# A change to a kernel

A Trainium2 kernel in raw Bass. Each change is traced through the code before it is run; then its result is given, and at the end why.

## The inputs

From the reference program:

~~~python
D_MODEL = 1024
BATCH = 1
SEQ = 128
DEPTH = 1
DEC_BATCH = 1
DEC_SEQ = 512
PAST_LEN = 128
GRID_W = 64
D_MIX = D_MODEL
GLA_HEADS = 4
GLA_WIDTH = D_MIX // 2
GLA_DV = GLA_WIDTH // GLA_HEADS
GLA_DK = GLA_DV // 2
GLA_LOWRANK = 16
GLA_GATE_NORM = 16.0
GLA_CHUNK = 64
SGU_WIDTH = D_MIX - GLA_WIDTH
SGU_GROUPS = 4
SGU_CH = SGU_WIDTH // SGU_GROUPS
SGU_CHUNK = 128
N_EXPERTS = 16
EC_CAPACITY_FACTOR = 2
D_EXPERT = 2048
EPS = 1e-6
QK_W = GLA_HEADS * GLA_DK
OFF_Q = 0
OFF_K = OFF_Q + QK_W
OFF_V = OFF_K + QK_W
OFF_G = OFF_V + GLA_WIDTH
OFF_AF = OFF_G + GLA_WIDTH
OFF_AB = OFF_AF + GLA_LOWRANK
OFF_U = OFF_AB + GLA_LOWRANK
OFF_SV = OFF_U + SGU_WIDTH
D_IN = OFF_SV + SGU_WIDTH
kernel_name = "hybrid_gla_sgu_ecmoe_diffusion_step"
_drawn_inputs = setup_inputs
def setup_inputs(seed: int = 0) -> dict:
    key = jax.random.key(seed)
    ks = jax.random.split(key, 32)
    f32 = jnp.float32
    nrm = lambda i, shape, s: jax.random.normal(ks[i], shape, f32) * s
    st_shape = (DEC_BATCH, DEPTH, GLA_HEADS, GLA_DK, GLA_DV)
    return {
        "x_prompt": nrm(0, (BATCH, SEQ, D_MODEL), 1.0),
        "x_sample": nrm(1, (DEC_BATCH, DEC_SEQ, D_MODEL), 1.0),
        "state_gla_fwd": nrm(2, st_shape, 0.5),
        "state_gla_bwd": nrm(3, st_shape, 0.5),
        "c": nrm(4, (DEC_BATCH, D_MODEL), 1.0),
        "c_ctx": nrm(5, (D_MODEL,), 1.0),
        "ada_w": nrm(6, (DEPTH, D_MODEL, 6 * D_MODEL), 0.5 * D_MODEL ** -0.5),
        "ada_b": nrm(7, (DEPTH, 6 * D_MODEL), 0.02),
        "norm1_w": 1.0 + nrm(8, (DEPTH, D_MODEL), 0.02),
        "w_in": nrm(9, (DEPTH, D_MODEL, D_IN), D_MODEL ** -0.5),
        "gla_wa2_f": nrm(10, (DEPTH, GLA_LOWRANK, QK_W), GLA_LOWRANK ** -0.5),
        "gla_ba_f": nrm(11, (DEPTH, QK_W), 0.1),
        "gla_wa2_b": nrm(12, (DEPTH, GLA_LOWRANK, QK_W), GLA_LOWRANK ** -0.5),
        "gla_ba_b": nrm(13, (DEPTH, QK_W), 0.1),
        "gla_norm_w": 1.0 + nrm(14, (DEPTH, GLA_DV), 0.02),
        "sgu_norm_w": 1.0 + nrm(15, (DEPTH, SGU_WIDTH), 0.02),
        "sgu_ws": nrm(16, (DEPTH, SGU_GROUPS, SGU_CHUNK, SGU_CHUNK), SGU_CHUNK ** -0.5),
        "sgu_bs": 1.0 + nrm(17, (DEPTH, SGU_GROUPS, SGU_CHUNK), 0.02),
        "w_out": nrm(18, (DEPTH, D_MIX, D_MODEL), D_MIX ** -0.5),
        "norm2_w": 1.0 + nrm(19, (DEPTH, D_MODEL), 0.02),
        "router_w": nrm(20, (DEPTH, D_MODEL, N_EXPERTS), D_MODEL ** -0.5),
        "exp_w1": nrm(21, (DEPTH, N_EXPERTS, D_MODEL, D_EXPERT), D_MODEL ** -0.5),
        "exp_w3": nrm(22, (DEPTH, N_EXPERTS, D_MODEL, D_EXPERT), D_MODEL ** -0.5),
        "exp_w2": nrm(23, (DEPTH, N_EXPERTS, D_EXPERT, D_MODEL), D_EXPERT ** -0.5),
        "final_norm_w": 1.0 + nrm(24, (D_MODEL,), 0.02),
    }
def setup_inputs(seed=0):
    import zlib
    import numpy as np
    out = dict(_drawn_inputs(seed))
    spreads = {}
    factors = {'state_gla_fwd': 8.0,
     'state_gla_bwd': 8.0,
     'gla_norm_w': 8.0,
     'sgu_norm_w': 8.0,
     'sgu_bs': 8.0,
     'norm2_w': 8.0,
     'final_norm_w': 2.873}
    for name, (base, spread) in spreads.items():
        noise = np.random.default_rng([zlib.crc32(name.encode()), seed]).standard_normal(out[name].shape)
        drawn = base * np.exp(spread * noise) if base else spread * noise
        out[name] = __import__('jax').numpy.asarray(drawn.astype(out[name].dtype))
    for name, factor in factors.items():
        out[name] = (out[name] * factor).astype(out[name].dtype)
    return out
~~~

## The kernel

This version passes the check below. Parts that the changes do not touch are left out, as marked.

~~~python
from contextlib import ExitStack
import numpy as np
import concourse.bass as bass
from concourse import mybir
ALU = mybir.AluOpType
ACT = mybir.ActivationFunctionType
F32 = mybir.dt.float32
I32 = mybir.dt.int32
U32 = mybir.dt.uint32
AX_X = mybir.AxisListType.X
P = 128
D = 1024
KT = D // P
SAMPLE, PROMPT = 512, 128
TILES = (SAMPLE + PROMPT) // P
ST = SAMPLE // P
TOK = SAMPLE + PROMPT
HEADS, DK, DV = 4, 64, 128
# ... lines 19 to 22 left out
GATE_NORM = 16.0
GROUPS = 4
EXPERTS = 16
FE = 2048
CAP_S, CAP_P = 2 * SAMPLE // EXPERTS, 2 * PROMPT // EXPERTS
SLOTS = CAP_S + CAP_P
GRID_W = 64
EPS = 1e-6
# ... lines 31 to 42 stand in the diff
    same = (j // CH) == (i // CH)
    ident = np.eye(P, dtype=np.float32)
    fwd = (same & (j <= i)).astype(np.float32)
    bwd = (same & (j > i)).astype(np.float32)
    keep = np.broadcast_to((np.arange(TOK) % CH != 0).astype(np.float32), (P, TOK))
    table = np.concatenate([ident, fwd, bwd, keep], axis=1).astype(np.float32)
    nf = D // 4
    omega = (1.0 / (np.float32(10000.0) ** (np.arange(nf, dtype=np.float32) / np.float32(nf)))).astype(np.float32)
# ... lines 51 to 66 stand in the diff
    names += [("g", t) for t in range(TILES)] + [("adaT", 5), ("adaR", 6)]
    names += [("kd", t) for t in range(TILES)] + [("ds", n) for n in range(CHUNKS)]
    names += [("u", t) for t in range(TILES)]
    names += [(name, t) for t in range(2) for name in ("attF", "attB")] + [("g1", qd) for qd in range(4)]
    names += [("adaT", 6), ("adaR", 7)]
    names += [("sv", 0), ("sv", 1), ("mix", 0), ("o", 0)] + [(name, t - i) for t in range(2, TILES) for i, name in enumerate(("sv", "mix"))]
    names += [("adaT", 7), ("adaR", 8), ("adaR", 9), ("mix", ST)] + [("adaT", 8), ("adaT", 9), ("bias_two",), ("mT", 0, 0), ("mT", 0, 1), ("bias",)]
    for t in range(2, TILES + 1):
# ... lines 75 to 79 left out
        if t >= 3:
            names += [("hT", t - 3, 0), ("hT", t - 3, 1)]
        names += [("out", t - 2, 1)]
        if t >= 3:
            names += [("logit", t - 3)]
# ... lines 85 to 93 stand in the diff
        in_bank[bank] += 1
    return numbers, in_bank
JOB, TRUNK_IN_BANK = job_numbers()
ROLES = [["R1_0"], ["R3_0"], ["R1_1"], ["R3_1"], ["R1_2"], ["R3_2"], ["Y_A"], ["Y_B"]]
ROLE_BANK = {role: b for b, roles in enumerate(ROLES) for role in roles}
# ... lines 99 to 101 left out
OUT_ORDER = [ST] + list(range(ST))
PART = 32
PADDED = 3 * PART
PARTS = 3
# ... lines 106 to 112 stand in the diff
CHUNK_SLOT = [slot for c, slot in TRUNK_CHUNKS]
def loads_up_to(n):
    return CHUNK_SLOT[:n + 1].count(CHUNK_SLOT[n])
def chunk_before(slot, n):
    before = [i for i in range(n) if CHUNK_SLOT[i] == slot]
    return before[-1] if before else None
EXPERT_SLOT = [3, 4, 5, 0, 1, 2]
LOADS_BEFORE = [CHUNK_SLOT.count(s) for s in range(RING)]
EXPERT_LOADS = 12
def trunk_kernel(nc, x_prompt, x_sample, s0_f, s0_b, c, c_ctx, ada_w, ada_b, norm1_w, w_in, wa2_f, ba_f,
                 wa2_b, ba_b, gla_norm_w, sgu_norm_w, sgu_ws, sgu_bs, w_out, norm2_w, router_w, w1, w3, w2,
                 final_norm_w, table, pos_row, pos_col, y_prompt, y_sample, new_f, new_b):
    with ExitStack() as ctx:
        def sb(name, cols):
            return ctx.enter_context(nc.sbuf_tensor(name, [P, cols], F32))
        def sem(name):
            return ctx.enter_context(nc.semaphore(name))
        ring = sb("ring", RING * CHUNK_F)
        consts = sb("consts", 3 * P + TOK)
        ident = consts[:, 0:P]
# ... lines 133 to 135 left out
        vecs = sb("vecs", 96)
# ... lines 137 to 140 left out
        silu_c = sb("silu_c", PART * KT)[:].rearrange("p (k w) -> p k w", w=PART)
        mod = sb("mod", 96)[:].rearrange("p (k w) -> p k w", w=2)
        amp1 = sb("amp1", 2 * KT)[:].rearrange("p (k w) -> p k w", w=2)
# ... lines 144 to 149 left out
        hT = feat[:].rearrange("p (k n) -> p k n", k=KT)
        xn2 = feat[:].rearrange("p (t d) -> p t d", t=TILES)
        probs = sb("probs", TILES * EXPERTS)[:].rearrange("p (t e) -> p t e", t=TILES)
        stats = sb("stats", 160)
        logits = sb("logits", TILES * EXPERTS)[:].rearrange("p (t e) -> p t e", t=TILES)
        chunk_decay = sb("chunk_decay", HEADS * CHUNKS)[:].rearrange("p (h n) -> p h n", h=HEADS)
        up = TRUNK_RING * CHUNK_F
        q = ring[:, up:up + 2560].rearrange("p (h n) -> p h n", h=HEADS)
        k = ring[:, up + 2560:up + 5120].rearrange("p (h n) -> p h n", h=HEADS)
        v = ring[:, up + 5120:up + 7680].rearrange("p (t n) -> p t n", t=TILES)
        g = ring[:, up + 7680:up + 10240].rearrange("p (t n) -> p t n", t=TILES)
# ... lines 161 to 168 stand in the diff
        rem = both[:, 5120:7680]
        states = both[:, 0:5120].rearrange("p (n h e) -> p n h e", n=CHUNKS, h=HEADS)
        xn = both[:, 0:5120].rearrange("p (t d) -> p t d", t=TILES)
# ... lines 172 to 176 left out
        vec_rows = both[:, 9088:9216]
        ws = both[:, 9216:9728].rearrange("p (g n) -> p g n", g=GROUPS)
# ... lines 179 to 225 left out
        psum = ctx.enter_context(nc.psum_tensor("psum", [P, BANKS, 512], F32))
        xn2_dram = nc.dram_tensor("xn2_dram", [TOK, D], F32, kind="Internal").ap()
        acc_dram = nc.dram_tensor("acc_dram", [TOK, D], F32, kind="Internal").ap()
        psum_filled = [sem(f"psum_filled{b}") for b in range(BANKS)]
# ... lines 230 to 236 stand in the diff
        xe_zeroed = sem("xe_zeroed")
        h_turned = [sem(f"h_turned{part}") for part in range(PARTS)]
        mod_summed = sem("mod_summed")
# ... lines 240 to 259 left out
        vecs_loaded = sem("vecs_loaded")
        ws_loaded = sem("ws_loaded")
        x_loaded = [sem(f"x_loaded{t}") for t in range(TILES)]
# ... lines 263 to 276 left out
        silu_c_ready = sem("silu_c_ready")
        x_pos_ready = sem("x_pos_ready")
        x_squared = sem("x_squared")
        x_recip = sem("x_recip")
# ... lines 281 to 288 stand in the diff
        cum_ready = sem("cum_ready")
        rem_ready = sem("rem_ready")
        exp_cum = sem("exp_cum")
# ... lines 292 to 322 left out
        def bank(n):
            return psum[:, n % BANKS, :]
        def wait_filled(eng, n):
            eng.wait_ge(psum_filled[n % BANKS], n // BANKS + 1)
        def wait_stored(eng, n):
            eng.wait_ge(psum_stored[n % BANKS], n // BANKS + 1)
        def wait_bank_free(pe, n):
            if n >= BANKS:
                wait_stored(pe, n - BANKS)
        def filled(ins, n):
            ins.then_inc(psum_filled[n % BANKS], 1)
        def stored(ins, n):
            ins.then_inc(psum_stored[n % BANKS], 1)
# ... lines 336 to 347 left out
        def chunk(slot):
            return ring[:, slot * CHUNK_F:(slot + 1) * CHUNK_F]
        def wait_trunk_chunk(pe, n):
            slot = CHUNK_SLOT[n]
            if slot in EXTRA:
                pe.wait_ge(extra_loaded[slot], 16)
                return extra[slot].rearrange("p (k n) -> p k n", k=KT)
            pe.wait_ge(slot_loaded[slot], 16 * loads_up_to(n))
            return chunk(slot).rearrange("p (k n) -> p k n", k=KT)
        def wait_expert_chunk(pe, m, expert):
            slot = EXPERT_SLOT[m % RING]
            pe.wait_ge(slot_loaded[slot], 16 * (LOADS_BEFORE[slot] + m // RING + 1) + expert * (16 * EXPERT_LOADS // RING))
            return chunk(slot)
        def wait_trunk_chunk_read(sp, n):
            name, col = TRUNK_CHUNKS[n][0]
            if name == "ada":
                wait_filled(sp, JOB["adaR", col // 512])
# ... lines 365 to 368 left out
            else:
                wait_filled(sp, JOB["out", TILES - 1, col // 512])
# ... lines 371 to 383 left out
        ada_k = ada_w[0].rearrange("(k p) n -> p k n", p=P)
        in_k = w_in[0].rearrange("(k p) n -> p k n", p=P)
# ... lines 386 to 392 left out
        def _(sp):
            sp.dma_start(pos_c, pos_col).then_inc(pos_loaded, 16)
            sp.dma_start(pos_r, pos_row).then_inc(pos_loaded, 16)
# ... lines 396 to 416 stand in the diff
                    sp.wait_ge(qe_ready, 1)
                    sp.wait_ge(ke_ready, 1)
                    sp.dma_start(states[0:DK, 0, :, :], s0_f[0, 0].rearrange("h d e -> d h e"))\
# ... lines 420 to 426 left out
            def load_expert_chunk(m, expert):
                slot = EXPERT_SLOT[m % RING]
                if m < 8:
                    which, k2 = EXPERT_CHUNKS[m]
                    src = (w1, w3)[which][0, bass.ds(expert, 1)].rearrange("a (p k) n -> p (a k) n", p=P)[:, 2 * k2:2 * k2 + 2, :]
                    dst = chunk(slot).rearrange("p (k n) -> p k n", k=2)
                else:
                    src = w2[0, bass.ds(expert, 1)].rearrange("a (p k) n -> p (a k) n", p=P)[:, (m - 8) * 4:(m - 8) * 4 + 4, :]
                    dst = chunk(slot).rearrange("p (k n) -> p k n", k=4)
                sp.dma_start(dst, src).then_inc(slot_loaded[slot], 16)
            wait_filled(sp, JOB["o", TILES - 1])
            sp.wait_ge(o_ready, TILES)
            for m in range(RING):
                if m >= 3:
                    wait_trunk_chunk_read(sp, chunk_before(EXPERT_SLOT[m], len(TRUNK_CHUNKS)))
# ... lines 442 to 463 left out
            sp.wait_ge(last_saved, 32)
        @block.gpsimd
        def _(pool):
# ... lines 467 to 473 stand in the diff
                pool.dma_start(a_up[lo + LOWRANK:lo + 2 * LOWRANK, :, DK:P], wa2_b[0].rearrange("r (h n) -> r h n", n=DK))\
                    .then_inc(wa_loaded, 16)
            pool.dma_start(w_a, in_k[:, :, COL_A:COL_A + 2 * LOWRANK]).then_inc(wa_loaded, 16)
            pool.dma_start(router, router_w[0].rearrange("(p k) e -> p k e", k=KT)).then_inc(router_loaded, 16)
            for i, src in enumerate((norm2_w[0], ada_b[0, 128 * SHIFT2:128 * SHIFT2 + D], ada_b[0, 128 * SCALE2:128 * SCALE2 + D])):
                pool.dma_start(vecs2[:, i, :], src.rearrange("(p k) -> p k", k=KT)).then_inc(vecs2_loaded, 16)
            pool.dma_start(sgu_w, sgu_norm_w.to_broadcast([P, 512])).then_inc(sguw_loaded, 16)
            wait_filled(pool, JOB["adaR", 3])
            nc.gpsimd.memset(att, 0.0).then_inc(pool_zeroed, 1)
            pool.wait_ge(ident_loaded, 16)
            nc.gpsimd.tensor_scalar(twice_diag, ident, 1.0, None, ALU.add).then_inc(twice_diag_ready, 1)
# ... lines 485 to 510 left out
            pool.indirect_dma_start(out=xe_rows[0:CAP_S, :], out_offset=None, in_=xn2_dram[0:SAMPLE, :],
                                    in_offset=bass.IndirectOffsetOnAxis(ap=slot_first_s[0:CAP_S, 0:1], axis=0)).then_inc(gathered, 16)
            save_rows(ST)
            pool.dma_start(final_w, final_norm_w.rearrange("(a n) -> a n", a=1).to_broadcast([P, D])).then_inc(final_loaded, 16)
            pool.wait_ge(xn2_saved, 16 * TILES)
            pool.wait_ge(slots_ready, 2)
            pool.indirect_dma_start(out=xe_rows_p, out_offset=None, in_=xn2_dram,
                                    in_offset=bass.IndirectOffsetOnAxis(ap=slot_first_p[0:CAP_P, 0:1], axis=0)).then_inc(gathered_p, 16)
            gather(1)
            for expert in range(LAST):
# ... lines 521 to 525 left out
                pool.indirect_dma_start(out=acc_dram, out_offset=bass.IndirectOffsetOnAxis(ap=slot_tok[0:SLOTS, expert:expert + 1], axis=0),
                                        in_=y[0:SLOTS, :], in_offset=None, compute_op=ALU.add).then_inc(acc_saved, 16)
# ... lines 528 to 533 left out
            pool.indirect_dma_start(out=y_sample.rearrange("b n d -> (b n) d"),
                                    out_offset=bass.IndirectOffsetOnAxis(ap=slot_tok[0:CAP_S, LAST:EXPERTS], axis=0),
                                    in_=last_out[0:CAP_S, :], in_offset=None).then_inc(last_saved, 16)
            pool.wait_ge(last_moved, 1)
            pool.indirect_dma_start(out=y_prompt.rearrange("b n d -> (b n) d"),
                                    out_offset=bass.IndirectOffsetOnAxis(ap=slot_out_p[0:CAP_P, LAST:EXPERTS], axis=0),
                                    in_=last_out_p, in_offset=None).then_inc(last_saved, 16)
# ... lines 541 to 546 stand in the diff
                for i in range(2):
                    for gr in range(4):
                        kt = 4 * i + gr
                        mm = nc.tensor.matmul(bank(n)[gr * PART:(gr + 1) * PART, :], silu_c[:, kt, :], w[:, kt, :],
                                              start=(i == 0), stop=(i == 1))
                filled(mm, n)
            def ada_turn(c5):
                wait_stored(pe, JOB["adaR", c5])
                n = JOB["adaT", c5]
                wait_bank_free(pe, n)
                for j in range(4):
                    mm = nc.tensor.transpose(bank(n)[:, j * P:(j + 1) * P], ada_rows_of(c5)[:, j * P:(j + 1) * P], ident)
                filled(mm, n)
            def ada_turn_by_row(c5):
                wait_stored(pe, JOB["adaR", c5])
# ... lines 562 to 569 left out
            def project(name, col, tiles=range(TILES)):
                w = wait_trunk_chunk(pe, CHUNK_OF["in", col])
                for t in tiles:
                    n = JOB[name, t]
                    wait_bank_free(pe, n)
                    for kt in range(KT):
                        mm = nc.tensor.matmul(bank(n), hT[:, kt, t * P:(t + 1) * P], w[:, kt, :],
                                              start=(kt == 0), stop=(kt == KT - 1))
                    filled(mm, n)
# ... lines 579 to 647 stand in the diff
            pe.wait_ge(hp_act, 2)
            n = JOB["qkP",]
            wait_bank_free(pe, n)
            for m in range(4):
                for kt in range(KT):
                    mm = nc.tensor.matmul(bank(n)[:, m * P:(m + 1) * P], w[:, kt, m * P:(m + 1) * P], hT[:, kt, SAMPLE:TOK],
# ... lines 654 to 656 left out
            pe.wait_ge(ws_loaded, 16)
# ... lines 658 to 757 left out
            pe.wait_ge(mod_summed, 6)
# ... lines 759 to 775 left out
            def mix_turn(t):
                pe.wait_ge(o_ready, t + 1)
                pe.wait_ge(s_ready, t + 1)
                for half in range(2):
                    n = JOB["mT", t, half]
                    wait_bank_free(pe, n)
                    src = o_rows(t) if half == 0 else s[:, t, :]
# ... lines 783 to 785 left out
            def mix_out(t, half):
                wait_stored(pe, JOB["mT", t, 0])
                wait_stored(pe, JOB["mT", t, 1])
                w = wait_trunk_chunk(pe, CHUNK_OF["out", 512 * half])
# ... lines 790 to 805 left out
            def route(t):
# ... lines 807 to 809 left out
                wait_stored(pe, JOB["hT", t, 0])
                wait_stored(pe, JOB["hT", t, 1])
# ... lines 812 to 829 left out
            pe.wait_ge(mod_summed, 8)
# ... lines 831 to 862 left out
            pe.wait_ge(mod_summed, 11)
# ... lines 864 to 869 left out
            pe.wait_ge(mod_summed, 12)
# ... lines 871 to 905 left out
            def expert_products(expert, first=False, last=False):
                def up(which, part, kt, w):
# ... lines 908 to 983 left out
        def _(act):
            steps = [0]
            def link(ins):
                steps[0] += 1
                ins.then_inc(act_step, 1)
                act.wait_ge(act_step, steps[0])
            act.dma_start(ident, table[:, 0:P]).then_inc(ident_loaded, 16)
            for row, src in vec_sources:
# ... lines 992 to 998 stand in the diff
                    wait_filled(act, n)
                    if at == 10:
                        act.wait_ge(o_ready, 1)
                    elif at == 11:
                        wait_filled(act, JOB["adaT", 10])
# ... lines 1004 to 1052 stand in the diff
                for mm in ([m] if m < 4 else range(4)):
                    dst, scale = (q, DK ** -0.5) if mm < 2 else (k, 1.0)
                    for hh in range(2):
                        for half in range(2):
                            src = bank(n)[hh * DK:(hh + 1) * DK, :] if m < 4 else bank(n)[hh * DK:(hh + 1) * DK, mm * P:(mm + 1) * P]
# ... lines 1058 to 1068 left out
            nc.scalar.activation(rem, rem, ACT.Ln, bias=1.0).then_inc(z_ln, 1)
# ... lines 1070 to 1077 left out
            nc.scalar.activation(z, cum, ACT.Exp, scale=1.0 / GATE_NORM).then_inc(exp_cum, 1)
            act.wait_ge(rem_ready, 1)
            nc.scalar.activation(rem, rem, ACT.Exp, scale=1.0 / GATE_NORM).then_inc(exp_rem, 1)
            act.wait_ge(exp_cum, 1)
            nc.scalar.activation(cum, cum, ACT.Exp, scale=-1.0 / GATE_NORM).then_inc(exp_neg, 1)
            nc.scalar.activation(chunk_decay, stats[:, 40:80].rearrange("p (h n) -> p h n", h=HEADS), ACT.Exp,
                                 scale=1.0 / GATE_NORM).then_inc(decay_ready, 1)
# ... lines 1085 to 1095 left out
            for ck in range(CHUNKS):
                n = JOB["ds", ck]
                wait_filled(act, n)
                src = bank(n).rearrange("p (h e) -> p h e", h=HEADS)
# ... lines 1100 to 1113 left out
            def mix_store(t):
# ... lines 1115 to 1120 left out
                stored(nc.scalar.activation(mixT[:, t % 2, 0:4, :], bank(n).rearrange("p (k n) -> p k n", k=4), ACT.Identity,
                                            bias=0.0, scale=vecs[:, V_GLAW:V_GLAW + 1]), n)
# ... lines 1123 to 1125 left out
            def square(t):
                act.wait_ge(x1_ready, t + 1)
                nc.scalar.activation(xn2[:, t, :], x[:, t, :], ACT.Square, accum_out=stats[:, 96:97]).then_inc(x1_squared, 1)
            def scale_rows(t):
                act.wait_ge(x1_recip, t + 1)
                nc.scalar.activation(x1_scale[:, t:t + 1], stats[:, 97:98], ACT.Sqrt).then_inc(x1_rs, 1)
                act.wait_ge(x1_rs, t + 1)
                nc.scalar.activation(xn2[:, t, :], x[:, t, :], ACT.Copy, scale=x1_scale[:, t:t + 1]).then_inc(xn2_ready, 1)
            def o_store(t):
# ... lines 1135 to 1140 left out
                nc.scalar.activation(stats[:, 108:112], stats[:, 104:108], ACT.Sqrt).then_inc(o_rs, 1)
# ... lines 1142 to 1152 left out
            for t in range(TILES):
# ... lines 1154 to 1157 left out
                nc.scalar.activation(stats[:, 84:88], stats[:, 80:84], ACT.Sqrt).then_inc(sgu_rs, 1)
# ... lines 1159 to 1204 left out
            for i, t in enumerate(OUT_ORDER):
                act.wait_ge(acc_loaded[t], 16)
                nc.scalar.activation(y_out[:, t, :], x[:, t, :], ACT.Square, accum_out=stats[:, 130 + i:131 + i]).then_inc(y_squared, 1)
            act.wait_ge(y_recip, 1)
            nc.scalar.activation(stats[:, 140:140 + TILES], stats[:, 135:135 + TILES], ACT.Sqrt).then_inc(y_rs, 1)
            for half in range(2):
                act.wait_ge(last_half, half + 1)
                nc.scalar.activation(last_sq, last_rows[:, half * 512:half * 512 + 512], ACT.Square,
                                     accum_out=stats[0:SLOTS, 145 + half:146 + half]).then_inc(last_squared, 1)
                act.wait_ge(last_squared, half + 1)
            act.wait_ge(last_recip, 1)
            nc.scalar.activation(stats[0:SLOTS, 148:149], stats[0:SLOTS, 147:148], ACT.Sqrt).then_inc(last_rs, 1)
            act.wait_ge(last_scaled, 1)
            nc.scalar.copy(last_out_p, last_out[CAP_S:SLOTS, :]).then_inc(last_moved, 1)
        @block.vector
        def _(dve):
            steps = [0]
            def link(ins):
                steps[0] += 1
                ins.then_inc(vec_step, 1)
                dve.wait_ge(vec_step, steps[0])
            def mean_recip(out, sums, width, then, own=link):
                own(nc.vector.tensor_scalar(out, sums, 1.0 / width, EPS, ALU.mult, ALU.add))
                nc.vector.reciprocal(out, out).then_inc(then, 1)
            wait_filled(dve, JOB["posC",])
            for t in range(ST):
                dve.wait_ge(x_loaded[t], 16)
# ... lines 1232 to 1251 stand in the diff
                for c5 in range(first, end):
                    n = JOB["adaT", c5]
                    wait_filled(dve, n)
                    half = slice((c5 % 2) * (P // 2), (c5 % 2 + 1) * (P // 2))
                    base, i = (SHIFT2, 1) if c5 < 8 else (SCALE2, 2)
# ... lines 1257 to 1259 left out
                    nc.vector.memset(stats[:, 158:159], 0.0).then_inc(mod_summed, 1)
                dve.wait_ge(mod_summed, end)
            def store_mod(first, end, wait=True):
                for c5 in range(first, end):
                    n = JOB["adaT", c5]
                    wait_filled(dve, n)
                    dst = mod[:, 4 * c5:4 * c5 + 4, :]
                    quarters = bank(n).rearrange("p (j q c) -> p j c q", j=4, q=4)[:, :, 0:2, :]
                    stored(nc.vector.tensor_reduce(dst, quarters, AX_X, ALU.add), n)
                    wait_stored(dve, n)
                    nc.vector.tensor_tensor(dst, dst, vecs[:, V_ADAB + 4 * c5:V_ADAB + 4 * c5 + 4, None].to_broadcast([P, 4, 2]),
# ... lines 1271 to 1309 stand in the diff
                stored(nc.vector.tensor_copy(aT[:, lo:hi], bank(n)[:, 0:hi - lo]), n)
            z3 = z.rearrange("p (h n) -> p h n", h=HEADS)
            cum3 = cum.rearrange("p (h n) -> p h n", h=HEADS)
# ... lines 1313 to 1335 left out
            nc.vector.tensor_tensor(cum4[DK:P], cum4[DK:P], z4[DK:P], ALU.add).then_inc(cum_ready, 1)
# ... lines 1337 to 1342 left out
            nc.vector.tensor_tensor(q2, q2, z, ALU.mult).then_inc(qe_ready, 1)
            dve.wait_ge(exp_rem, 1)
            nc.vector.tensor_tensor(rem, k2, rem, ALU.mult).then_inc(kdT_ready, 1)
            dve.wait_ge(exp_neg, 1)
            dve.wait_ge(kdT_ready, 1)
            nc.vector.tensor_tensor(k2, k2, cum, ALU.mult).then_inc(ke_ready, 1)
            dve.wait_ge(ident_loaded, 16)
            nc.vector.tensor_reduce(sel, ident.rearrange("p (q c) -> p c q", q=4)[:, 0:2, :], AX_X, ALU.add).then_inc(sel_ready, 1)
# ... lines 1351 to 1380 left out
            def head_norm(t):
# ... lines 1382 to 1389 left out
                nc.vector.tensor_tensor(ot, ot, g[:, t, :], ALU.mult).then_inc(o_ready, 1)
# ... lines 1391 to 1481 left out
            def softmax(lo, hi):
# ... lines 1483 to 1486 left out
                nc.vector.tensor_tensor(part, part, top[:, :, None].to_broadcast([P, n, EXPERTS]), ALU.subtract).then_inc(max_ready, 1)
# ... lines 1488 to 1528 left out
            def modulate(src, half, own, parts=xe_parts):
                kt = slice(4 * half, 4 * half + 4)
                first, end = parts[0][0].start, parts[-1][0].stop
                src = src[:, 0:4 * (end - first)].rearrange("p (k n) -> p k n", k=4)
# ... lines 1533 to 1584 left out
            src = bank(n)[:, 0:KT * CAP_P].rearrange("p (k n) -> p k n", k=KT)
# ... lines 1586 to 1602 left out
            def add_last():
                nc.vector.tensor_tensor(last_rows[0:CAP_S, 512:D], last_rows[0:CAP_S, 512:D], y[0:CAP_S, 512:D], ALU.add).then_inc(last_half, 1)
# ... lines 1605 to 1699 left out
~~~

## The check

Each version is built for the chip and then run in the instruction-level simulator with its race detector on. The run must end, and the outputs must be finite and agree with the reference within bounds. A version can fail by a data race, a semaphore race, a deadlock, NaN or inf, wrong values, a read of memory that it has not written, or a refusal by the build. The simulator fills memory that was never written with NaN and refuses most reads of bytes that still belong to an earlier tile. The race detector takes semaphore waits and drains, with what follows from them, as order. Queue order serves between TensorE's matmuls and transposes, except in the row-tile case below; on another engine it does not order a compute instruction's write after an earlier compute instruction's read, whatever the distance. It also counts as data races, when nothing orders them, two engines on one PSUM bank and 32-partition quadrant, reads included; two matmuls from different row tiles of one tiling mode into one bank and quadrant; and two Pool instructions in which different Q7 cores both read or both write the same 16 partitions, the cores being counted from each operand's start partition. A wait on an engine's compute instruction covers its earlier compute instructions. Most reads of SBUF or PSUM bytes last written under another tensor's name are refused, padding included.

## Change 1, to the kernel above

~~~diff
--- before.py
+++ after.py
@@ -31,12 +31,15 @@
 LAST = EXPERTS - 1
 COL_QK, COL_V, COL_G, COL_A, COL_U, COL_SV = 0, 512, 1024, 1536, 1568, 2080
 BANKS = 8
-ADA_ORDER = [0, 2, 1, 3] + list(range(4, 12))
+ADA_ORDER = list(range(12))
+PAIRS = KT // 2
 CHUNK_F = 4096
 RING = 6
 TRUNK_RING = 3
 V_ADAB, V_C, V_CCTX, V_N1, V_BS, V_BA, V_GLAW, V_ROWS = 0, 48, 56, 64, 72, 76, 80, 81
-SHIFT1, SCALE1, GATE1, SHIFT2, SCALE2, GATE2 = 0, 8, 16, 24, 32, 40
+GATE1, SHIFT2, SCALE2, GATE2 = 16, 24, 32, 40
+def shift1(kt):
+    return 4 * (kt // 2) + kt % 2
 def shape_constants():
     j = np.arange(P)[:, None]
     i = np.arange(P)[None, :]
@@ -51,16 +54,19 @@
     def emb(n):
         a = np.arange(n, dtype=np.float32)[:, None] * omega[None, :]
         return np.concatenate([np.sin(a), np.cos(a)], axis=-1).astype(np.float32)
-    return table, emb(SAMPLE // GRID_W), emb(GRID_W)
-FIRST_KT, LATE_KT = (0, 1, 2, 3), (4, 5, 6, 7)
+    token = np.arange(SAMPLE)[None, :]
+    row_of = (token // GRID_W == np.arange(SAMPLE // GRID_W)[:, None]).astype(np.float32)
+    col_of = (token[:, 0:P] % GRID_W == np.arange(GRID_W)[:, None]).astype(np.float32)
+    return table, np.concatenate([emb(SAMPLE // GRID_W), row_of], axis=1), np.concatenate([emb(GRID_W), col_of], axis=1)
+FRONT = {("posC",): 4, ("posR", 0): 5, ("posR", 1): 6, ("vec",): 1, ("posR", 2): 7, ("posR", 3): 0, ("xT", 0): 2, ("xT", 1): 3,
+         ("adaR", 0): 1, ("xT", 2): 4, ("xT", 3): 5, ("adaT", 0): 6, ("xTp", 0): 7, ("xTp", 1): 0, ("qkS", 0): 1, ("qkS", 1): 2,
+         ("qkS", 2): 0, ("qkS", 3): 3, ("adaR", 1): 6, ("adaT", 1): 7, ("xT", 4): 4, ("xT", 5): 5, ("adaR", 2): 6, ("adaT", 2): 7,
+         ("xT", 6): 4, ("xT", 7): 5, ("adaR", 3): 6, ("adaT", 3): 7}
 PLACED = {("out", ST, 0): 0, ("out", ST, 1): 1, ("pS",): 2, ("adaR", 11): 3, ("g2", 0): 4, ("g2", 2): 5, ("slotsS",): 7,
           ("adaT", 11): 6, ("g2", 1): 2, ("g2", 3): 3, ("XS", 0): 4, ("XS", 1): 7, ("hT", ST, 0): 5,
           ("hT", ST, 1): 6, ("logit", ST): 4, ("pP",): 7, ("slots",): 5, ("XP",): 6}
 def job_numbers():
-    names = [("posC",)] + [("posR", t) for t in range(ST)] + [("vec",)]
-    names += [("adaR", 0)] + [("xT", k) for k in LATE_KT] + [("xTp", h) for h in range(2)]
-    names += [("adaR", 2), ("adaT", 0)] + [("xT", k) for k in FIRST_KT] + [("adaT", 2)]
-    names += [("qkS", m) for m in range(4)] + [("adaR", 1), ("adaT", 1), ("adaR", 3), ("adaT", 3)]
+    names = list(FRONT)
     names += [("qkP",), ("adaR", 4), ("wsT",)]
     names += [("aS",), ("aP",)] + [("zS", h) for h in range(HEADS)] + [("zP",)]
     names += [("v", t) for t in range(TILES)] + [("adaT", 4), ("adaR", 5)]
@@ -85,9 +91,9 @@
     names += [("hT", ST - 1, 0), ("hT", ST - 1, 1), ("adaR", 11), ("logit", ST - 1), ("pS",), ("out", ST, 0), ("out", ST, 1)]
     names += [("g2", 0), ("g2", 2), ("slotsS",), ("adaT", 11), ("g2", 1), ("g2", 3)]
     names += [("XS", 0), ("XS", 1), ("hT", ST, 0), ("hT", ST, 1), ("logit", ST), ("pP",), ("slots",), ("XP",)]
-    numbers, in_bank, turn = {}, [0] * BANKS, 0
+    numbers, in_bank, turn = {}, [0] * BANKS, 4
     for name in names:
-        bank = PLACED.get(name)
+        bank = FRONT.get(name, PLACED.get(name))
         if bank is None:
             bank, turn = turn % BANKS, turn + 1
         numbers[name] = in_bank[bank] * BANKS + bank
@@ -106,7 +112,7 @@
 EXPERT_CHUNKS = [(which, k2) for k2 in range(KT // 2) for which in range(2)]
 ADA = [("ada", 512 * c) for c in range(12)]
 EXTRA = ("first", "second")
-TRUNK_CHUNKS = [(ADA[0], 0), (ADA[2], 1), (("in", COL_QK), 2), (ADA[1], "first"), (ADA[3], "second"), (ADA[4], 0), (("in", COL_V), 1),
+TRUNK_CHUNKS = [(ADA[0], 0), (ADA[1], 1), (("in", COL_QK), 2), (ADA[2], "first"), (ADA[3], "second"), (ADA[4], 0), (("in", COL_V), 1),
                 (ADA[5], 2), (("in", COL_G), 0), (ADA[6], 1), (("in", COL_U), 2), (ADA[7], 0), (("in", COL_SV), 1), (ADA[8], 2),
                 (ADA[9], 0), (("out", 0), 1), (("out", 512), 2), (ADA[10], 0), (ADA[11], 0)]
 CHUNK_OF = {c: n for n, (c, slot) in enumerate(TRUNK_CHUNKS)}
@@ -161,8 +167,8 @@
         att = ring[:, up + 10240:up + 11264].rearrange("p (b h n) -> p b h n", b=2, h=HEADS)
         twice_diag = ring[:, up + 11264:up + 11392]
         extra = {"first": ring[:, up + 4096:up + 8192], "second": ring[:, up + 8192:up + 12288]}
-        pos_r = ring[0:SAMPLE // GRID_W, up:up + 512]
-        pos_c = ring[0:GRID_W, up + 512:up + 1024]
+        pos_r = ring[0:SAMPLE // GRID_W, up:up + 1024]
+        pos_c = ring[0:GRID_W, up + 1024:up + 1024 + 512 + P]
         both = sb("both", 15872)
         z = both[:, 0:2560]
         cum = both[:, 2560:5120]
@@ -230,7 +236,8 @@
         psum_stored = [sem(f"psum_stored{b}") for b in range(BANKS)]
         slot_loaded = [sem(f"slot_loaded{s}") for s in range(RING)]
         extra_loaded = {name: sem(f"extra_loaded_{name}") for name in EXTRA}
-        qk_first_loaded = sem("qk_first_loaded")
+        qk_pair_loaded = [sem(f"qk_pair_loaded{c}") for c in range(PAIRS - 1)]
+        ada_shift_loaded = [sem(f"ada_shift_loaded{c}") for c in range(PAIRS)]
         w13_read = sem("w13_read")
         w2_read = sem("w2_read")
         silu_c_zeroed = sem("silu_c_zeroed")
@@ -281,8 +288,6 @@
         x_rs = sem("x_rs")
         xn_ready = sem("xn_ready")
         mod_ready = sem("mod_ready")
-        hs_act = sem("hs_act")
-        hs_dve = sem("hs_dve")
         hp_act = sem("hp_act")
         hp_dve = sem("hp_dve")
         z_ln = sem("z_ln")
@@ -396,21 +401,21 @@
             for t in range(ST):
                 sp.dma_start(x[:, t, :], sample_x[:, t, :]).then_inc(x_loaded[t], 16)
             sp.dma_start(x[:, ST, :], prompt_x).then_inc(x_loaded[ST], 16)
-            qk_first, qk_second = (in_k[:, k0:k0 + 4, COL_QK:COL_QK + 512] for k0 in (0, 4))
             qk_slot = chunk(CHUNK_SLOT[CHUNK_OF["in", COL_QK]]).rearrange("p (k n) -> p k n", k=KT)
+            first_pieces = [(chunk(0), slot_loaded[0]), (chunk(1), slot_loaded[1])] + [(extra[name], extra_loaded[name]) for name in EXTRA]
+            for c, (piece, loaded) in enumerate(first_pieces):
+                for half, own in enumerate((ada_shift_loaded[c], loaded)):
+                    sp.dma_start(piece.rearrange("p (k s n) -> p k s n", k=KT, s=2)[:, :, half, :],
+                                 ada_k[:, :, D * half + 256 * c:D * half + 256 * (c + 1)]).then_inc(own, 16)
+                sp.dma_start(qk_slot[:, 2 * c:2 * c + 2, :], in_k[:, 2 * c:2 * c + 2, COL_QK:COL_QK + 512])\
+                    .then_inc(qk_pair_loaded[c] if c < PAIRS - 1 else slot_loaded[2], 16)
             for n, ((name, col), slot) in enumerate(TRUNK_CHUNKS):
-                if (name, col) == ("in", COL_QK):
-                    sp.dma_start(qk_slot[:, 0:4, :], qk_first).then_inc(qk_first_loaded, 16)
+                if n < 5:
                     continue
-                if n == 5:
-                    sp.dma_start(qk_slot[:, 4:8, :], qk_second).then_inc(slot_loaded[2], 16)
                 if slot not in EXTRA and chunk_before(slot, n) is not None:
                     wait_trunk_chunk_read(sp, chunk_before(slot, n))
                 src = {"ada": ada_k, "in": in_k, "out": out_k}[name][:, :, col:col + 512]
-                if slot in EXTRA:
-                    sp.dma_start(extra[slot].rearrange("p (k n) -> p k n", k=KT), src).then_inc(extra_loaded[slot], 16)
-                else:
-                    sp.dma_start(chunk(slot).rearrange("p (k n) -> p k n", k=KT), src).then_inc(slot_loaded[slot], 16)
+                sp.dma_start(chunk(slot).rearrange("p (k n) -> p k n", k=KT), src).then_inc(slot_loaded[slot], 16)
                 if n == 5:
                     sp.dma_start(consts[:, P:], table[:, P:3 * P + TOK]).then_inc(consts_loaded, 16)
                 if n == 11:
@@ -467,7 +472,7 @@
             nc.gpsimd.memset(silu_c, 0.0).then_inc(silu_c_zeroed, 1)
             nc.gpsimd.memset(a_up, 0.0).then_inc(wa_zeroed, 1)
             pool.wait_ge(wa_zeroed, 1)
-            pool.wait_ge(mod_ready, 2)
+            pool.wait_ge(mod_ready, PAIRS)
             for gr in range(4):
                 lo = gr * PART
                 pool.dma_start(a_up[lo:lo + LOWRANK, :, 0:DK], wa2_f[0].rearrange("r (h n) -> r h n", n=DK)).then_inc(wa_loaded, 16)
@@ -541,6 +546,8 @@
         @block.tensor
         def _(pe):
             def ada_product(c5):
+                if c5 < PAIRS:
+                    pe.wait_ge(ada_shift_loaded[c5], 16)
                 w = wait_trunk_chunk(pe, CHUNK_OF["ada", 512 * c5])
                 n = JOB["adaR", c5]
                 wait_bank_free(pe, n)
@@ -579,69 +586,60 @@
             pe.wait_ge(ident_loaded, 16)
             pe.wait_ge(pos_loaded, 32)
             n = JOB["posC",]
-            for half in range(2):
-                mm = nc.tensor.matmul(bank(n)[GRID_W * half:GRID_W * (half + 1), :], ident[0:GRID_W, 0:GRID_W], pos_c, start=True, stop=True)
-            filled(mm, n)
+            filled(nc.tensor.matmul(bank(n), pos_c[:, 512:512 + P], pos_c[:, 0:512], start=True, stop=True), n)
             for t in range(ST):
+                if t == 2:
+                    pe.wait_ge(vecs_loaded, 16 * 8)
+                    n = JOB["vec",]
+                    filled(nc.tensor.transpose(bank(n)[:, 0:V_ROWS], vec_rows[0:V_ROWS, :], ident[0:V_ROWS, 0:V_ROWS]), n)
                 n = JOB["posR", t]
-                for half in range(2):
-                    row = ident[0:SAMPLE // GRID_W, 2 * t + half:2 * t + half + 1].to_broadcast([SAMPLE // GRID_W, GRID_W])
-                    mm = nc.tensor.matmul(bank(n)[GRID_W * half:GRID_W * (half + 1), :], row, pos_r, start=True, stop=True)
-                filled(mm, n)
-            pe.wait_ge(vecs_loaded, 16 * 8)
-            n = JOB["vec",]
-            filled(nc.tensor.transpose(bank(n)[:, 0:V_ROWS], vec_rows[0:V_ROWS, :], ident[0:V_ROWS, 0:V_ROWS]), n)
-            pe.wait_ge(silu_c_ready, 1)
-            ada_product(0)
+                filled(nc.tensor.matmul(bank(n), pos_r[:, 512 + P * t:512 + P * (t + 1)], pos_r[:, 0:512], start=True, stop=True), n)
             def turn_x(kt):
                 n = JOB["xT", kt]
                 wait_bank_free(pe, n)
                 for t in range(ST):
                     mm = nc.tensor.transpose(bank(n)[:, t * P:(t + 1) * P], xn[:, t, kt * P:(kt + 1) * P], ident)
                 filled(mm, n)
-            pe.wait_ge(xn_ready, TILES)
-            for kt in LATE_KT:
-                turn_x(kt)
-            for half in range(2):
+            def turn_x_prompt(half):
                 n = JOB["xTp", half]
                 wait_bank_free(pe, n)
                 for j in range(4):
                     kt = 4 * half + j
                     mm = nc.tensor.transpose(bank(n)[:, j * P:(j + 1) * P], xn[:, ST, kt * P:(kt + 1) * P], ident)
                 filled(mm, n)
-            ada_product(2)
-            ada_turn(0)
-            for kt in FIRST_KT:
-                turn_x(kt)
-            ada_turn(2)
-            def wait_modulated(kt):
-                if kt in FIRST_KT:
-                    wait_stored(pe, JOB["xT", kt])
-                else:
-                    pe.wait_ge(hs_dve if kt % 2 else hs_act, kt // 2 - 1)
+            w = chunk(CHUNK_SLOT[CHUNK_OF["in", COL_QK]]).rearrange("p (k n) -> p k n", k=KT)
             def qk_sample(m, kt):
+                if kt == 0:
+                    wait_bank_free(pe, JOB["qkS", m])
                 return nc.tensor.matmul(bank(JOB["qkS", m]), w[:, kt, m * P:(m + 1) * P], hT[:, kt, 0:SAMPLE],
                                         start=(kt == 0), stop=(kt == KT - 1))
-            w = chunk(CHUNK_SLOT[CHUNK_OF["in", COL_QK]]).rearrange("p (k n) -> p k n", k=KT)
-            pe.wait_ge(qk_first_loaded, 16)
-            for kt in range(4):
-                wait_modulated(kt)
+            pe.wait_ge(xn_ready, TILES)
+            turn_x(0)
+            turn_x(1)
+            pe.wait_ge(silu_c_ready, 1)
+            ada_product(0)
+            turn_x(2)
+            turn_x(3)
+            ada_turn(0)
+            turn_x_prompt(0)
+            turn_x_prompt(1)
+            for kt in range(6):
+                if kt % 2 == 0:
+                    pe.wait_ge(qk_pair_loaded[kt // 2], 16)
+                wait_stored(pe, JOB["xT", kt])
                 for m in range(4):
-                    if kt == 0:
-                        wait_bank_free(pe, JOB["qkS", m])
                     qk_sample(m, kt)
-                    if (kt, m) == (1, 3):
-                        ada_product(1)
-                    if (kt, m) == (2, 3):
-                        ada_turn(1)
-                    if (kt, m) == (3, 0):
-                        ada_product(3)
-            ada_turn(3)
+                    if kt % 2 == 1 and m == 0:
+                        ada_turn(kt // 2 + 1)
+                if kt == 2 or kt == 4:
+                    turn_x(kt + 2)
+                    turn_x(kt + 3)
+                if kt % 2 == 0:
+                    ada_product(kt // 2 + 1)
             wait_trunk_chunk(pe, CHUNK_OF["in", COL_QK])
-            for kt in range(4, KT):
-                wait_modulated(kt)
             for m in range(4):
-                for kt in range(4, KT):
+                for kt in (6, 7):
+                    wait_stored(pe, JOB["xT", kt])
                     mm = qk_sample(m, kt)
                 filled(mm, JOB["qkS", m])
             pe.wait_ge(hp_dve, 2)
@@ -992,7 +990,7 @@
                 act.dma_start(vec_rows[row:row + src.shape[0], 0:src.shape[1]], src).then_inc(vecs_loaded, 16)
             act.dma_start(vec_rows[V_BA:V_BA + HEADS, DK:P], ba_b.rearrange("a (h n) -> (a h) n", n=DK)).then_inc(vecs_loaded, 16)
             act.wait_ge(silu_c_zeroed, 1)
-            nc.scalar.activation(stats[:, 157:158], silu_c[:, 0, 4:5], ACT.Sqrt)
+            nc.scalar.activation(stats[:, 159:160], silu_c[:, 0, 4:5], ACT.Silu)
             def store_ada_rows(first, end):
                 for at in range(first, end):
                     n = JOB["adaR", ADA_ORDER[at]]
@@ -1004,49 +1002,38 @@
                     elif at >= 2:
                         wait_filled(act, JOB["adaT", ADA_ORDER[at - 2]])
                     stored(nc.scalar.copy(ada_rows_of(ADA_ORDER[at]), bank(n)), n)
-            for t in (0, 1, ST, 2, 3):
-                if t < ST:
-                    act.wait_ge(x_pos_ready, t + 1)
-                else:
-                    act.wait_ge(x_loaded[ST], 16)
+            for t in range(ST):
+                if t == 1:
+                    wait_stored(act, JOB["vec",])
+                    nc.scalar.activation(silu_c[:, :, 0:2], vecs[:, V_C:V_C + 16].rearrange("p (w k) -> p k w", w=2), ACT.Silu)\
+                        .then_inc(silu_c_ready, 1)
+                    nc.scalar.activation(stats[:, 149:150], silu_c[:, 0, 4:5], ACT.Sqrt)
+                act.wait_ge(x_pos_ready, t + 1)
                 nc.scalar.activation(xn[:, t, :], x[:, t, :], ACT.Square, accum_out=stats[:, t:t + 1]).then_inc(x_squared, 1)
             act.wait_ge(x_recip, 1)
             nc.scalar.activation(stats[:, 10:15], stats[:, 5:10], ACT.Sqrt).then_inc(x_rs, 1)
-            wait_stored(act, JOB["vec",])
-            nc.scalar.activation(silu_c[:, :, 0:2], vecs[:, V_C:V_C + 16].rearrange("p (w k) -> p k w", w=2), ACT.Silu).then_inc(silu_c_ready, 1)
             act.wait_ge(x_rs, 1)
-            nc.scalar.activation(xn[:, ST - 1, :], x[:, ST - 1, :], ACT.Copy, scale=stats[:, 10 + ST - 1:10 + ST]).then_inc(xn_ready, 1)
-            store_ada_rows(0, 1)
-            for kt in LATE_KT[0::2]:
+            for t in (2, 3):
+                nc.scalar.activation(xn[:, t, :], x[:, t, :], ACT.Copy, scale=stats[:, 10 + t:11 + t]).then_inc(xn_ready, 1)
+            for c in range(PAIRS):
+                store_ada_rows(c, c + 1)
+                act.wait_ge(mod_ready, c + 1)
+                kt = 2 * c
                 n = JOB["xT", kt]
                 wait_filled(act, n)
-                stored(nc.scalar.copy(hT[:, kt, 0:SAMPLE], bank(n)), n)
-            n = JOB["xTp", 0]
-            wait_filled(act, n)
-            stored(nc.scalar.copy(hT[:, 0:4, SAMPLE:TOK], bank(n).rearrange("p (k n) -> p k n", k=4)), n)
-            store_ada_rows(1, 2)
-            act.dma_start(ws, sgu_ws[0].rearrange("g p q -> p g q")).then_inc(ws_loaded, 16)
-            for first, four in ((0, FIRST_KT), (4, LATE_KT)):
-                act.wait_ge(mod_ready, first // 4 + 1)
-                for kt in four[0::2]:
-                    n = JOB["xT", kt]
-                    src = bank(n) if first == 0 else hT[:, kt, 0:SAMPLE]
-                    if first == 0:
-                        wait_filled(act, n)
-                    else:
-                        wait_stored(act, n)
-                    ins = nc.scalar.activation(hT[:, kt, 0:SAMPLE], src, ACT.Identity, bias=mod[:, SHIFT1 + kt, 0:1], scale=amp1[:, kt, 0:1])
-                    if first == 0:
-                        stored(ins, n)
-                    else:
-                        ins.then_inc(hs_act, 1)
-                wait_stored(act, JOB["xTp", first // 4])
-                for kt in four[0::2]:
-                    ins = nc.scalar.activation(hT[:, kt, SAMPLE:TOK], hT[:, kt, SAMPLE:TOK], ACT.Identity, bias=mod[:, SHIFT1 + kt, 1:2],
-                                               scale=amp1[:, kt, 1:2])
-                ins.then_inc(hp_act, 1)
-                if first == 0:
-                    store_ada_rows(2, 4)
+                stored(nc.scalar.activation(hT[:, kt, 0:SAMPLE], bank(n), ACT.Identity, bias=mod[:, shift1(kt), 0:1],
+                                            scale=amp1[:, kt, 0:1]), n)
+                if c == 0:
+                    n = JOB["xTp", 0]
+                    wait_filled(act, n)
+                    stored(nc.scalar.copy(hT[:, 0:4, SAMPLE:TOK], bank(n).rearrange("p (k n) -> p k n", k=4)), n)
+                    act.dma_start(ws, sgu_ws[0].rearrange("g p q -> p g q")).then_inc(ws_loaded, 16)
+                if c % 2 == 1:
+                    wait_stored(act, JOB["xTp", c // 2])
+                    for kt in (2 * c - 2, 2 * c):
+                        ins = nc.scalar.activation(hT[:, kt, SAMPLE:TOK], hT[:, kt, SAMPLE:TOK], ACT.Identity, bias=mod[:, shift1(kt), 1:2],
+                                                   scale=amp1[:, kt, 1:2])
+                    ins.then_inc(hp_act, 1)
             for m in range(5):
                 n = JOB["qkS", m] if m < 4 else JOB["qkP",]
                 wait_filled(act, n)
@@ -1232,20 +1219,22 @@
                 nc.vector.tensor_tensor(x[:, t, 512:D], x[:, t, 512:D], bank(JOB["posC",]), ALU.add)
                 n = JOB["posR", t]
                 wait_filled(dve, n)
-                ins = nc.vector.tensor_tensor(x[:, t, 0:512], x[:, t, 0:512], bank(n), ALU.add)
-                ins.then_inc(x_pos_ready, 1)
-            n = JOB["vec",]
-            wait_filled(dve, n)
-            stored(nc.vector.tensor_copy(vecs[:, 0:V_ROWS], bank(n)[:, 0:V_ROWS]), n)
+                nc.vector.tensor_tensor(x[:, t, 0:512], x[:, t, 0:512], bank(n), ALU.add).then_inc(x_pos_ready, 1)
+                if t == 1:
+                    n = JOB["vec",]
+                    wait_filled(dve, n)
+                    stored(nc.vector.tensor_copy(vecs[:, 0:V_ROWS], bank(n)[:, 0:V_ROWS]), n)
+            dve.wait_ge(x_loaded[ST], 16)
+            link(nc.vector.tensor_tensor(xn[:, ST, :], x[:, ST, :], x[:, ST, :], ALU.mult))
+            nc.vector.tensor_reduce(stats[:, ST:ST + 1], xn[:, ST, :], AX_X, ALU.add).then_inc(x_squared, 1)
             dve.wait_ge(x_pos_ready, ST)
             for n in [JOB["posC",]] + [JOB["posR", t] for t in range(ST)]:
                 ins = nc.vector.memset(stats[:, 150 + n:151 + n], 0.0)
                 stored(ins, n)
-            dve.wait_ge(x_loaded[ST], 16)
             dve.wait_ge(x_squared, TILES)
             mean_recip(stats[:, 5:10], stats[:, 0:5], D, x_recip)
             dve.wait_ge(x_rs, 1)
-            for t in (0, 1, 2, ST):
+            for t in (0, 1, ST):
                 nc.vector.tensor_scalar(xn[:, t, :], x[:, t, :], stats[:, 10 + t:11 + t], None, ALU.mult).then_inc(xn_ready, 1)
             def store_mod_by_row(first, end):
                 dve.wait_ge(vecs2_loaded, 48)
@@ -1271,39 +1260,36 @@
                                             ALU.add).then_inc(mod_summed, 1)
                 if wait:
                     dve.wait_ge(mod_summed, end)
-            for kt in LATE_KT[1::2]:
+            ada_bias = vecs[:, V_ADAB:V_ADAB + 2 * KT].rearrange("p (s k) -> p s k", s=2)
+            for c in range(PAIRS):
+                n = JOB["adaT", c]
+                wait_filled(dve, n)
+                four = mod[:, 4 * c:4 * c + 4, :]
+                quarters = bank(n).rearrange("p (j q c) -> p j c q", j=4, q=4)[:, :, 0:2, :]
+                stored(nc.vector.tensor_reduce(four, quarters, AX_X, ALU.add), n)
+                wait_stored(dve, n)
+                four = four.rearrange("p (s k) w -> p s k w", s=2)
+                nc.vector.tensor_tensor(four, four, ada_bias[:, :, 2 * c:2 * c + 2, None].to_broadcast([P, 2, 2, 2]), ALU.add)\
+                    .then_inc(mod_summed, 1)
+                dve.wait_ge(mod_summed, c + 1)
+                ks = slice(2 * c, 2 * c + 2)
+                nc.vector.scalar_tensor_tensor(amp1[:, ks, :], four[:, 1], 1.0, vecs[:, V_N1 + 2 * c:V_N1 + 2 * c + 2, None].to_broadcast([P, 2, 2]),
+                                               ALU.add, ALU.mult).then_inc(mod_ready, 1)
+                dve.wait_ge(mod_ready, c + 1)
+                kt = 2 * c + 1
                 n = JOB["xT", kt]
                 wait_filled(dve, n)
-                stored(nc.vector.tensor_copy(hT[:, kt, 0:SAMPLE], bank(n)), n)
-            n = JOB["xTp", 1]
-            wait_filled(dve, n)
-            stored(nc.vector.tensor_copy(hT[:, 4:8, SAMPLE:TOK], bank(n).rearrange("p (k n) -> p k n", k=4)), n)
-            for first, four in ((0, FIRST_KT), (4, LATE_KT)):
-                store_mod(first // 4, first // 4 + 1, wait=False)
-                store_mod(first // 4 + 2, first // 4 + 3, wait=False)
-                dve.wait_ge(mod_summed, 2 * (first // 4 + 1))
-                ks = slice(first, first + 4)
-                nc.vector.scalar_tensor_tensor(amp1[:, ks, :], mod[:, SCALE1 + first:SCALE1 + first + 4, :], 1.0,
-                                               vecs[:, V_N1 + first:V_N1 + first + 4, None].to_broadcast([P, 4, 2]), ALU.add, ALU.mult)\
-                    .then_inc(mod_ready, 1)
-                dve.wait_ge(mod_ready, first // 4 + 1)
-                for kt in four[1::2]:
-                    n = JOB["xT", kt]
-                    src = bank(n) if first == 0 else hT[:, kt, 0:SAMPLE]
-                    if first == 0:
-                        wait_filled(dve, n)
-                    else:
-                        wait_stored(dve, n)
-                    ins = nc.vector.tensor_scalar(hT[:, kt, 0:SAMPLE], src, amp1[:, kt, 0:1], mod[:, SHIFT1 + kt, 0:1], ALU.mult, ALU.add)
-                    if first == 0:
-                        stored(ins, n)
-                    else:
-                        ins.then_inc(hs_dve, 1)
-                wait_stored(dve, JOB["xTp", first // 4])
-                for kt in four[1::2]:
-                    ins = nc.vector.tensor_scalar(hT[:, kt, SAMPLE:TOK], hT[:, kt, SAMPLE:TOK], amp1[:, kt, 1:2], mod[:, SHIFT1 + kt, 1:2],
-                                                  ALU.mult, ALU.add)
-                ins.then_inc(hp_dve, 1)
+                stored(nc.vector.tensor_scalar(hT[:, kt, 0:SAMPLE], bank(n), amp1[:, kt, 0:1], mod[:, shift1(kt), 0:1], ALU.mult, ALU.add), n)
+                if c == 0:
+                    n = JOB["xTp", 1]
+                    wait_filled(dve, n)
+                    stored(nc.vector.tensor_copy(hT[:, 4:8, SAMPLE:TOK], bank(n).rearrange("p (k n) -> p k n", k=4)), n)
+                if c % 2 == 1:
+                    wait_stored(dve, JOB["xTp", c // 2])
+                    for kt in (2 * c - 1, 2 * c + 1):
+                        ins = nc.vector.tensor_scalar(hT[:, kt, SAMPLE:TOK], hT[:, kt, SAMPLE:TOK], amp1[:, kt, 1:2], mod[:, shift1(kt), 1:2],
+                                                      ALU.mult, ALU.add)
+                    ins.then_inc(hp_dve, 1)
             for name, lo, hi in (("aS", 0, SAMPLE), ("aP", SAMPLE, TOK)):
                 n = JOB[name,]
                 wait_filled(dve, n)
~~~

### Trace

1. Hunks, in order.
- Constants: `ADA_ORDER` becomes the identity; `PAIRS` = 4; `shift1(kt)` replaces `SHIFT1`; `SCALE1` goes.
- Position tables gain one-hot columns.
- `FRONT` fixes the banks of 28 early jobs; `turn` starts at 4.
- `TRUNK_CHUNKS`: ADA[1] in slot 1, ADA[2] in "first".
- `pos_r`, `pos_c` grow in `ring`.
- Semaphores: three removed, 3 + 4 added.
- SP: interleaved shift/scale pieces and QK in pairs.
- Pool waits `mod_ready` 4.
- PE: one matmul per position job, new order of turns, products and QK.
- ACT: Silu earlier, dummies to stats 159 and 149, one loop over pairs.
- DVE: prompt square sum, earlier vec copy, one loop over pairs.

2. Are the position values still right? `emb(8)` is [8,512] and `row_of` [8,512], so `pos_row` is 1024 wide; `emb(64)` plus `col_of` is 640. The slices are up..up+1024 and up+1024..up+1664. "first" begins at up+4096, so they are disjoint. Column p of `col_of` selects row p%64; `row_of` columns 128t..128t+127 select rows 2t and 2t+1. These are the rows the two half matmuls produced. Operands have K=64 or 8, M=128, N=512: one bank each. `q` overwrites these bytes only after qkS is filled, long after PE read them.

3. Job numbers by bank, in list order:
- 0: posR3, xTp1, qkS2.
- 1: vec, adaR0, qkS0.
- 2: xT0, qkS1. 3: xT1, qkS3.
- 4: posC, xT2, xT4, xT6. 5: posR0, xT3, xT5, xT7.
- 6: posR1, adaT0, adaR1, adaR2, adaR3.
- 7: posR2, xTp0, adaT1, adaT2, adaT3.

The counts sum to 28. The old list also had 28 names, and 28 mod 8 = 4, so qkP keeps bank 4. Does PE issue each bank in this order? It issues xT0, xT1, adaR0, xT2, xT3, adaT0, xTp0, xTp1, qk kt=0, adaR1, adaT1 within kt=1, xT4, xT5, adaR2 after kt=2, adaT2, xT6, xT7, adaR3, adaT3. Every bank list matches. Jobs without `wait_bank_free` (posC, posR, vec) are first in their banks.

4. Does the front deadlock? DVE t=0,1 needs posR0 and posR1, which PE fills before waiting on the vec loads. ACT issues those loads before its first wait. ACT's t=1 waits for vec stored, which DVE gives after `x_pos_ready` 2. PE then fills posR2 and posR3, and DVE proceeds. It closes.

5. Do the statistics come complete? ACT increments `x_squared` four times and DVE once; the wait is for 5, the whole sum, so no subset meets it. DVE's product into `xn[:, ST, :]` is waited through `link` before the reduce reads it. The `x_squared` wait covers that reduce before `stats[:, 0:5]` is read and before xn[ST] is overwritten. ACT's squares of tiles 0 and 1 precede `x_rs`, which DVE awaits before rewriting those tiles. ACT awaits `x_rs` before tiles 2 and 3. `xn_ready` totals 2 + 3 = 5.

6. Do the memset columns collide? Job numbers are 4, 5, 6, 7, 0, so columns are 154..157 and 150. ACT's dummy formerly at 157 now writes 159 and 149, inside the 160 columns. Printed uses stop at 148 and 158; omitted uses cannot be judged. The memsets follow the wait on `x_pos_ready` 4, so PSUM reads are finished when `stored` fires. The dummies read column 4 of `silu_c`, zeroed by Pool and awaited.

7. Pair c=0. PE waits `ada_shift_loaded[0]` and `slot_loaded[0]` at 16, so both halves have landed. adaR0 waits for vec stored. ACT copies the rows and adaT0 follows in bank 6 after posR1's memset. DVE reduces, adds bias and makes amp1; `mod_ready` 1. ACT stores xT0 and xTp0, DVE xT1 and xTp1. The QK kt=0 matmuls need adaR0, xT0, xTp1 and xT1 stored: all available without further PE work.

8. Pair c=1. adaR1 needs adaT0 stored. ACT copies it without needing adaT1; adaT1 needs xTp0 stored, given in c=0. ACT and DVE store xT2 and xT3, already filled. PE kt=2 then issues xT4 and xT5, whose predecessors are xT2 and xT3. adaR2 needs adaR1 stored. At c=2, ACT waits for adaT0 filled before reusing rows. The middle trip closes.

9. Last pair. After kt=4, xT6 and xT7 follow xT4 and xT5 stored; adaR3 follows adaR2; adaT3 is issued inside kt=5 after adaT2 stored. ACT and DVE each reach hp count 2, after waiting for xTp0 at c=1 and xTp1 at c=3. No cycle appears.

10. Are semaphores ambiguous? Bank 7's stored increments alternate DVE, ACT, DVE, but each fill waits for the preceding store, so value 2 always includes xTp0. The same chain holds on bank 6.

11. Is the column mapping right? Piece c holds shift columns 256c..256c+255, then scale columns 1024+256c onward. Its four transposes give mod[4c], mod[4c+1] for shifts 2c, 2c+1 and mod[4c+2], mod[4c+3] for scales. For kt=5, `shift1` gives 4*2+1 = 9, right. The bias view offers vecs columns kt and 8+kt. `four[:, 1]` is [P,2,2], matching amp1 and the norm weights. The bias add has three free dimensions on each operand; the Trainium skill (DVE scalar operands page) speaks of three 3-D patterns for this layout, and the partitions come from dim 0 apart from these.

12. Are scalar reads visible? The same-engine hazard in the Trainium skill (VectorE: DVE Perf Modes) says a fresh [P,1] operand needs a semaphore. DVE waits `psum_stored`, `mod_summed` c+1 and `mod_ready` c+1; ACT waits `mod_ready`. Later pairs write disjoint columns. `mod_summed` still reaches 4 before c5=4.

13. Ring reuse: slot 0's second load waits for adaR0, slot 1's for adaR1, and both PE products waited on both halves. QK pairs are awaited at kt 0, 2, 4, and `slot_loaded[2]` before 6, so it stays 16. `k` overlaps "first", read by adaR2 before any qkS is filled. Pool's `att` memset waits for adaR3, the reader of "second". `w_a` and `a_up` loads wait for `mod_ready` 4, after every front transpose.

14. PSUM accumulation: each open qkS group has its own bank, and ada jobs use bank 6 meanwhile, so no start flag clears another group's bits. Qk groups hold banks 0 to 3 only.

15. Forecast: no fault on the printed lines. The riskiest access is qkS2 and qkS3 opening on banks 0 and 3 while DVE may still read xTp1 and xT1; `wait_bank_free(pe, JOB["qkS", m])` at kt=0 closes it. Residual risk lies in omitted users of stats columns and in the builder's treatment of the four-dimensional add.

Verdict before the run: it passes the check (chance of passing: 85 in 100).

### Result

The version passed the check. It also gave the right result on a Trainium2 chip.

## Why change 1 passed

A near version failed with a data race:

~~~text
RaceCondition: Single-core race (core 0)
WRITE(stats) without proper synchronization with prior op WRITE(stats) which is Activation instruction #10, but this WRITE is only synchronized with Activation instructions through #0.
Prior Instruction I-2765 : ACT Activation wait:S[silu_c_zeroed]>=1 out=[dt.float32@stats_set+157:[[160, 128], [1, 1]]] in=[dt.float32@silu_c_set+4:[[256, 128], [1, 1]], 0, 1, 0] func=ActivationFunctionType.Silu 
Current Instruction I-3175 : DVE Memset out=[dt.float32@stats_set+157:[[160, 128], [1, 1]]] mode=Const constant=0  update:S[psum_stored7]++1
~~~

From that version to this one:

~~~diff
--- before.py
+++ after.py
@@ -991,5 +991,5 @@
             act.dma_start(vec_rows[V_BA:V_BA + HEADS, DK:P], ba_b.rearrange("a (h n) -> (a h) n", n=DK)).then_inc(vecs_loaded, 16)
             act.wait_ge(silu_c_zeroed, 1)
-            nc.scalar.activation(stats[:, 157:158], silu_c[:, 0, 4:5], ACT.Silu)
+            nc.scalar.activation(stats[:, 159:160], silu_c[:, 0, 4:5], ACT.Silu)
             def store_ada_rows(first, end):
                 for at in range(first, end):
@@ -1008,5 +1008,5 @@
                     nc.scalar.activation(silu_c[:, :, 0:2], vecs[:, V_C:V_C + 16].rearrange("p (w k) -> p k w", w=2), ACT.Silu)\
                         .then_inc(silu_c_ready, 1)
-                    nc.scalar.activation(stats[:, 158:159], silu_c[:, 0, 4:5], ACT.Sqrt)
+                    nc.scalar.activation(stats[:, 149:150], silu_c[:, 0, 4:5], ACT.Sqrt)
                 act.wait_ge(x_pos_ready, t + 1)
                 nc.scalar.activation(xn[:, t, :], x[:, t, :], ACT.Square, accum_out=stats[:, t:t + 1]).then_inc(x_squared, 1)
~~~

The easiest place to break was the scratch column written by `nc.vector.memset(stats[:, 150 + n:151 + n], 0.0)`, because `n` is a job number and `FRONT` changes those numbers. In the kernel before the change, posC and posR took numbers 0 to 4, so columns 150 to 154, and ACT's dummy at column 157 was clear of them. Now posC, posR0, posR1, posR2 and posR3 are 4, 5, 6, 7 and 0, so the memsets write columns 154 to 157 and 150. DVE reaches them after `dve.wait_ge(x_pos_ready, ST)` and before any of its waits on ACT, so nothing orders an ACT write to column 157 that comes before `act.wait_ge(x_recip, 1)`, as the dummy does, against them.

The near version shows this. Its message pairs ACT's Silu at `stats_set+157` (I-2765) with DVE's Memset at `stats_set+157` (I-3175), which increments `psum_stored7`: that is posR2, number 7. The rule is the check's: two writes that nothing orders are a data race.

`nc.scalar.activation(stats[:, 159:160], silu_c[:, 0, 4:5], ACT.Silu)` moves the write off that column. The second dummy moves from 158 to 149. Column 158 is also written by the later `mod_summed` memset, but DVE has by then waited on `x_rs`, an ACT increment issued after that dummy, so that pair was likely ordered (not run). No printed line uses 149 or 159 otherwise.

The trace in hindsight. Step 6 decided it: columns 154 to 157 and 150, with the dummies at 159 and 149. It did not spell out that a dummy at 157 would race, and step 15 ranked the `qkS` bank reuse as riskiest instead; that reuse is closed by `wait_bank_free`, as stated.

Step 14 is false in "ada jobs use bank 6 meanwhile": adaR1 to adaR3 are in bank 6, but adaT1 to adaT3 are in bank 7. Its conclusion stands, since `qkS` holds banks 0 to 3.

The pass settles the two doubts left open in steps 6 and 15: the omitted users of `stats` raise no race with these columns, and the builder accepts the add with three free dimensions. The chip run separately gave the right result.

To carry over. When a change renumbers jobs, recompute every address derived from a job number, here `stats[:, 150 + n:151 + n]`, and compare it with the fixed scratch columns that other engines write without an ordering wait.
